# A change to a kernel

A Trainium2 kernel in Tile. Each change is traced through the code before it is run; then its result is given, and at the end why.

## The inputs

From the reference program:

~~~python
D_MODEL = 1024
BATCH = 1
SEQ = 2048
DEPTH = 2
DEC_BATCH = 8
DEC_SEQ = 16
PAST_LEN = 2048
CHUNK = 64
N_AB_LAYERS = (DEPTH + 1) // 2
N_POOL_LAYERS = DEPTH // 2
EPS = 1e-6
NEG_INF = -1e30
A_HEADS = 8
A_KV_HEADS = 2
A_HEAD_DIM = 64
A_WIDTH = A_HEADS * A_HEAD_DIM
A_KV_WIDTH = A_KV_HEADS * A_HEAD_DIM
WINDOW = 128
WINDOW_CHUNKS = WINDOW // CHUNK
B_HEADS = 4
B_HEAD_DIM = 128
B_WIDTH = B_HEADS * B_HEAD_DIM
CONV_W = 4
POOL_SIZES = (2, 4, 8, 16)
POOL_GROUPS = len(POOL_SIZES)
C_WIDTH = D_MODEL
C_GROUP = C_WIDTH // POOL_GROUPS
POOL_HIST = max(POOL_SIZES) - 1
AB_WIDTHS = (A_WIDTH, A_KV_WIDTH, A_KV_WIDTH, A_WIDTH, 3 * B_WIDTH, B_WIDTH, B_HEADS, B_HEADS)
AB_IN = sum(AB_WIDTHS)
kernel_name = 'hybrid_swa_deltanet_pool_stream_step'
_drawn_inputs = setup_inputs
def setup_inputs(seed: int = 0) -> dict:
    key = jax.random.key(seed)
    ks = jax.random.split(key, 24)
    f32 = jnp.float32
    na, npl = N_AB_LAYERS, N_POOL_LAYERS
    def nrm(k, shape, s):
        return jax.random.normal(k, shape, f32) * s
    dt = jnp.exp(jax.random.uniform(ks[12], (na, B_HEADS), f32, math.log(1e-3), math.log(1e-1)))
    dt_bias = dt + jnp.log(-jnp.expm1(-dt))
    return {
        'x_prompt': nrm(ks[0], (BATCH, SEQ, D_MODEL), 1.0),
        'x_sample': nrm(ks[1], (DEC_BATCH, DEC_SEQ, D_MODEL), 1.0),
        'cache_a_k': nrm(ks[2], (na, DEC_BATCH, WINDOW, A_KV_HEADS, A_HEAD_DIM), 1.0),
        'cache_a_v': nrm(ks[3], (na, DEC_BATCH, WINDOW, A_KV_HEADS, A_HEAD_DIM), 1.0),
        'state_b_s': nrm(ks[4], (na, DEC_BATCH, B_HEADS, B_HEAD_DIM, B_HEAD_DIM), 0.1),
        'state_b_conv': nrm(ks[5], (na, DEC_BATCH, CONV_W - 1, 3 * B_WIDTH), 1.0),
        'state_c_pool': nrm(ks[6], (npl, DEC_BATCH, POOL_HIST, C_WIDTH), 1.0),
        'norm_ab': 1.0 + nrm(ks[7], (na, D_MODEL), 0.02),
        'w_in_ab': nrm(ks[8], (na, D_MODEL, AB_IN), D_MODEL ** -0.5),
        'q_norm_a': 1.0 + nrm(ks[9], (na, A_HEAD_DIM), 0.02),
        'k_norm_a': 1.0 + nrm(ks[10], (na, A_HEAD_DIM), 0.02),
        'sinks_a': nrm(ks[11], (na, A_HEADS), 0.5),
        'conv_b': nrm(ks[13], (na, CONV_W, 3 * B_WIDTH), CONV_W ** -0.5),
        'a_log_b': jnp.log(jax.random.uniform(ks[14], (na, B_HEADS), f32, 1.0, 16.0)),
        'dt_bias_b': dt_bias,
        'o_norm_b': 1.0 + nrm(ks[15], (na, B_HEAD_DIM), 0.02),
        'w_out_ab': nrm(ks[16], (na, A_WIDTH + B_WIDTH, D_MODEL), (A_WIDTH + B_WIDTH) ** -0.5),
        'norm_c': 1.0 + nrm(ks[17], (npl, D_MODEL), 0.02),
        'w_in_c': nrm(ks[18], (npl, D_MODEL, 2 * C_WIDTH), D_MODEL ** -0.5),
        'w_grp_c': nrm(ks[19], (npl, POOL_GROUPS, C_GROUP, C_GROUP), C_GROUP ** -0.5),
        'scale_c': 1.0 + nrm(ks[20], (npl, C_WIDTH), 0.1),
        'w_out_c': nrm(ks[21], (npl, C_WIDTH, D_MODEL), C_WIDTH ** -0.5),
    }
def setup_inputs(seed=0):
    import zlib
    import numpy as np
    out = dict(_drawn_inputs(seed))
    spreads = {}
    factors = {'q_norm_a': 49.665, 'sinks_a': 200.0, 'o_norm_b': 6.621, 'norm_c': 2.866}
    for name, (base, spread) in spreads.items():
        noise = np.random.default_rng([zlib.crc32(name.encode()), seed]).standard_normal(out[name].shape)
        drawn = base * np.exp(spread * noise) if base else spread * noise
        out[name] = jnp.asarray(drawn.astype(out[name].dtype))
    for name, factor in factors.items():
        out[name] = (out[name] * factor).astype(out[name].dtype)
    return out
~~~

## The kernel

This version passes the check below. Parts that the changes do not touch are left out, as marked.

~~~python
from contextlib import ExitStack
import concourse.bass as bass
import concourse.tile as tile
from concourse import bass_utils, mybir
from concourse._compat import with_exitstack
F32 = mybir.dt.float32
F32R = mybir.dt.float32r
AF = mybir.ActivationFunctionType
ALU = mybir.AluOpType
AX = mybir.AxisListType
PSUM = bass.MemoryType.PSUM
DRAM = bass.MemoryType.DRAM
P = 128
# ... lines 14 to 16 left out
NBAT = 8
DSEQ = 16
HA = 8
HB = 4
EPS = 1e-6
POOLS = (2, 4, 8, 16)
HIST = 15
C_Q, C_K, C_G, C_B, C_BG, C_BA = 0, 512, 768, 1280, 2816, 3328
GROUPS = [(0, 4, True), (4, 4, False), (8, 4, False), (12, 4, False)]
NBMAX = 5
TMAX = NBMAX * P
NT = 2
NWB = 3
# ... lines 30 to 43 stand in the diff
    same = i // DSEQ == j // DSEQ
# ... lines 45 to 54 stand in the diff
        slope = 2.0 ** -(np.repeat(SAMPLE_HEADS[jp], DSEQ) + 1.0)
        old = np.abs(q[:, None] + 128 - np.arange(P)[None, :])
        new = np.abs(q[:, None] - np.arange(DSEQ)[None, :])
        b = -slope[:, None] * np.concatenate([old, new, new], axis=1)
        b[0:64, P + DSEQ:] = -1.0e30
        b[64:, P:P + DSEQ] = -1.0e30
        cols.append(b)
    t["biass"] = np.concatenate(cols, axis=1)
    t["wcnt"] = np.concatenate([np.tile(w / np.minimum(np.arange(HIST) + 1.0, w), (P, 1)) for w in POOLS], axis=1)
    return np.concatenate([np.asarray(t[n], np.float32) for n, _ in TABS], axis=1)
def weight_plan():
    import numpy as np
    plan = []
    def add(part, cut):
        plan.append((part, cut))
    def cols(name, c):
        return lambda w: w[name][:, c].reshape(KT, P, len(c)).transpose(1, 0, 2)
    def rows(name, k0, c0):
        return lambda w: w[name].reshape(KT, P, D)[k0:k0 + 4, :, c0:c0 + 256].transpose(1, 0, 2)
    def k_half(name, k0, c):
        return lambda w: w[name].reshape(KT, P, -1)[k0:k0 + 4][:, :, c].transpose(1, 0, 2)
    def out_rows(pr, c0):
        def cut(w):
            a = w["out"][0:512].reshape(2, 4, 64, D)[:, 2 * pr:2 * pr + 2, :, c0:c0 + 256]
            b = w["out"][512:].reshape(4, P, D)[2 * pr:2 * pr + 2, :, c0:c0 + 256]
            return np.concatenate([a.transpose(0, 2, 1, 3).reshape(P, 2, 256), b.transpose(1, 0, 2)], axis=1)
        return cut
    def grp(gi):
        return lambda w: w["grp"][gi].reshape(2, P, 256).transpose(1, 0, 2)
    def span(c0, n):
        return np.arange(c0, c0 + n)
# ... lines 86 to 88 left out
    def queries(pr):
# ... lines 90 to 92 left out
        c = np.concatenate([span(C_Q + 256 * g + P * pr, P) for g in range(2)])
        for k in range(2):
            add("A", k_half("in", 4 * k, c))
    for k in range(2):
        add("A", k_half("in", 4 * k, np.concatenate([span(C_K, 256), span(C_BA, 8)])))
# ... lines 98 to 100 left out
    for pr in range(2):
        for h in (2 * pr, 2 * pr + 1):
            add("G", cols("in", span(C_BG + P * h, P)))
        for j in (2 * pr, 2 * pr + 1):
            add("G", cols("in", np.concatenate([span(C_G + 256 * g + 64 * j, 64) for g in range(2)])))
# ... lines 106 to 113 left out
    for hf in range(2):
        for c in range(4):
            add("O", rows("out_c", 4 * hf, 256 * c))
    return plan
W_SHAPE = {"B": (8, P), "G": (8, P), "C": (8, P), "O": (4, 256), "W": (2, 256), "A": (4, 256)}
W_FIRST = (4, 264)
VECS = [("g_ab", KT), ("g_c", KT), ("scale", KT), ("o_norm", 1), ("q_norm", 1), ("taps", 48), ("k_norm", 64), ("k_col", 1),
        ("dt_bias", HB), ("a_log", HB), ("sinkp", 8), ("sinks_s", 2)]
NVEC = sum(w for _, w in VECS)
NTOK = SEQ + NBAT * DSEQ
def layout(inp):
    import numpy as np
# ... lines 126 to 132 stand in the diff
    out["xt"] = x.T.reshape(KT, P, NTOK).transpose(1, 0, 2)
    w = {"in": inp["w_in_ab"][0], "out": inp["w_out_ab"][0], "in_c": inp["w_in_c"][0],
# ... lines 135 to 148 stand in the diff
    out["cache_kt"] = ck.reshape(NBAT, P, P).transpose(2, 0, 1)
    out["cache_v"] = cv.reshape(NBAT, P, P).transpose(1, 0, 2)
    out["state_s"] = inp["state_b_s"][0].transpose(1, 2, 0, 3)
    out["state_conv"] = inp["state_b_conv"][0].reshape(NBAT, 3, 12, P).transpose(3, 2, 0, 1)
    out["state_pool"] = inp["state_c_pool"][0].reshape(NBAT, HIST, KT, P).transpose(3, 2, 0, 1)
    out["tables"] = shape_tables()
    return {n: np.ascontiguousarray(a) for n, a in out.items()}
OUTS = [("y", (NTOK, D)), ("p_ak", (P, P)), ("p_av", (P, P)), ("p_bs", (HB, P, P)), ("p_bconv", (P, 12, 3)),
        ("p_cpool", (P, KT, HIST)), ("s_ak", (P, P)), ("s_av", (P, P)), ("s_bs", (HB, P, NBAT, P)),
        ("s_bconv", (P, 12, NBAT, 3)), ("s_cpool", (P, KT, NBAT, HIST))]
def arrange(o):
    import numpy as np
    r = [o["y"][None, 0:SEQ], o["y"][SEQ:].reshape(NBAT, DSEQ, D),
         o["p_ak"].reshape(1, 1, P, 2, 64), o["p_av"].reshape(1, 1, P, 2, 64), o["p_bs"][None, None],
         o["p_bconv"].transpose(2, 1, 0).reshape(1, 1, 3, 1536),
         o["p_cpool"].transpose(2, 1, 0).reshape(1, 1, HIST, D),
         o["s_ak"].reshape(1, NBAT, DSEQ, 2, 64), o["s_av"].reshape(1, NBAT, DSEQ, 2, 64),
         o["s_bs"].transpose(2, 0, 1, 3)[None],
         o["s_bconv"].transpose(2, 3, 1, 0).reshape(1, NBAT, 3, 1536),
         o["s_cpool"].transpose(2, 3, 1, 0).reshape(1, NBAT, HIST, D)]
    return tuple(np.ascontiguousarray(a) for a in r)
@with_exitstack
def hybrid_kernel(
    ctx: ExitStack,
    tc: tile.TileContext,
    x, xt, wts, vecs, cache_kt, cache_v, state_s, state_conv, state_pool, tables,
    y, p_ak, p_av, p_bs, p_bconv, p_cpool, s_ak, s_av, s_bs, s_bconv, s_cpool,
):
    nc = tc.nc
    V, S, G, T_, Q = nc.vector, nc.scalar, nc.gpsimd, nc.tensor, nc.sync
    cst = ctx.enter_context(tc.tile_pool(name="cst", bufs=1))
    wp = ctx.enter_context(tc.tile_pool(name="wp", bufs=2))
    sb = ctx.enter_context(tc.tile_pool(name="sb", bufs=2))
    ps = ctx.enter_context(tc.tile_pool(name="ps", bufs=2, space=PSUM))
    dr = ctx.enter_context(tc.tile_pool(name="dr", bufs=2, space=DRAM))
    uid = [0]
    def nm(t):
        uid[0] += 1
        return f"{t}_{uid[0]}"
    def const(shape, tag, dt=F32):
        return cst.tile(shape, dt, tag=tag, name=tag)
    def buf(shape, tag, bufs=2, dt=F32):
        return sb.tile(shape, dt, tag=tag, name=nm(tag), bufs=bufs)
    def psum(tag, shape=(P, 512)):
        return ps.tile(list(shape), F32, tag=tag, name=nm(tag))
    def bc(ap, n):
        return ap.unsqueeze(len(ap.shape)).to_broadcast(list(ap.shape) + [n])
    def bcm(ap, n):
        return ap.unsqueeze(1).to_broadcast([ap.shape[0], n] + list(ap.shape[1:]))
    def f32(ap):
        return ap.bitcast(F32)
    mm = T_.matmul
# ... lines 201 to 205 left out
    def slot(shape, dt=F32):
        size = 1
        for s in shape[1:]:
            size *= s
        while True:
            if size <= SMALL and free_small:
                tag = free_small.pop(0)
                break
            if free_big:
                tag = free_big.pop(0)
                break
            if not progress():
                raise RuntimeError("no slot: " + ", ".join(v[2] for v in held.values()))
        v = sb.tile(list(shape), dt, tag=tag, name=nm(tag), bufs=1)
        held[id(v)] = (tag, v, str(shape))
        return v
    def room(k):
        while len(free_big) + len(free_small) < k:
            yield None
    def drop(*vs):
        for v in vs:
            tag = held.pop(id(v))[0]
            (free_big if tag[0] == "B" else free_small).append(tag)
# ... lines 229 to 231 left out
    class Job:
        def __init__(self, gen, t):
            self.gen, self.t, self.alive, self.busy, self.wait = gen, t, True, False, False
        def step(self):
# ... lines 236 to 244 left out
            self.wait = d is None
            self.t += 0.64 if d is None else d
    def start(gen, us=0.0):
# ... lines 248 to 253 left out
    def tick(us):
        now[0] += us
        while pend and pend[0][0] <= now[0]:
            pend.pop(0)[1]()
        for j in list(jobs):
            while j.alive and not j.busy and j.t <= now[0]:
# ... lines 260 to 270 left out
    def finish(*js):
        for j in js:
            while j is not None and j.alive:
# ... lines 274 to 278 left out
    def flush():
        while pend:
# ... lines 281 to 283 left out
    def worker():
        while True:
            while not queue:
                yield None
            running[0] = True
            yield from queue.pop(0)
            running[0] = False
    work = start(worker())
    def drain():
        while queue or running[0]:
            if work.busy:
                raise RuntimeError("the queue waits for itself")
# ... lines 296 to 310 stand in the diff
    XL = const([P, KT * TMAX], "XL", F32R)
    plan = []
    o = 0
    for i, (part, _) in enumerate(weight_plan()):
        shp = list(W_FIRST if i < 2 else W_SHAPE[part])
        size = P * shp[0] * shp[1]
        plan.append((shp, wts[o:o + size].rearrange("(p k n) -> p k n", p=P, k=shp[0]), SHARE[part]))
        o += size
    nw = len(plan)
    plan = plan * len(GROUPS)
    ready = {}
    early = []
    wpos = [0, 0]
    kept = [dr.tile([P, 2] + plan[i][0], F32, tag=f"wk{i}", name=f"wk{i}", bufs=1) for i in range(nw)]
    stores = []
    def w_prep(n):
        shp, src, share = plan[n]
        if n >= nw:
            both = wp.tile([P, 2] + shp, F32R, tag="w", name=nm("w"), bufs=NWB)
            Q.dma_start(f32(both), kept[n % nw])
            ready[n] = (both[:, 0], both[:, 1])
            return
        if n < 2:
# ... lines 334 to 340 stand in the diff
        S.copy(hi, st)
        m = shp[0] * share // 8
# ... lines 343 to 350 stand in the diff
        if len(stores) > 1 or n == nw - 1:
            for dst, v in stores.pop(0):
                Q.dma_start(dst, v)
        if n == nw - 1:
            for dst, v in stores.pop(0):
                Q.dma_start(dst, v)
        ready[n] = (hi, lo)
    def weight_ahead(n):
        while wpos[1] <= min(n, len(plan) - 1):
            w_prep(wpos[1])
            wpos[1] += 1
    def weight():
# ... lines 363 to 366 left out
    def rsqrt_pool(out, in_, n):
        G.tensor_tensor(out, in_, nhalf[:, 0:n], op=ALU.pow)
    def dims(gix):
        _, npb, samp = GROUPS[gix]
        nb = npb + (1 if samp else 0)
        return nb, nb * P
    def operand(gix):
        n = dims(gix)[1]
        return (XH[:, 0:KT * n].rearrange("p (k t) -> p k t", k=KT),
                XL[:, 0:KT * n].rearrange("p (k t) -> p k t", k=KT))
    def token(gix, b):
        p0, npb, _ = GROUPS[gix]
        return P * (p0 + b) if b < npb else SEQ
    def load_x(gix, b):
        v = slot([P, D])
        t = token(gix, b)
        Q.dma_start(v, x[t:t + P, :])
# ... lines 384 to 390 left out
    def inv_rms(ss, m):
# ... lines 392 to 394 left out
        rs = buf([P, 4], "rs", 4)
        rsqrt_pool(rs[:, 0:m], ms[:, 0:m], m)
        return rs
    def norm_rows(x, o):
        ss = buf([P, 4, 2], "ss", 4)
        squares(x, ss[:, 0, :])
        rs = inv_rms(ss, 1)
        S.mul(o[:, 0:512], x[:, 0:512], rs[:, 0:1])
        V.tensor_scalar_mul(o[:, 512:D], x[:, 512:D], rs[:, 0:1])
    def norm_cols(xs, b0, gain, xh, xl):
        w = P * len(xs)
        t0 = P * b0
        for k in range(KT):
            pt = psum("tp")
# ... lines 409 to 414 left out
    def norm_input(gix, chunks, spare):
        xh, xl = operand(gix)
        for b0, b1 in chunks:
# ... lines 418 to 436 left out
            drop(*xs)
            rs = inv_rms(ss, m)
            yield NRM
            pt = psum("tp")
            for i in range(m):
                T_.transpose(pt[:, P * i:P * i + P], rs[:, i:i + 1].to_broadcast([P, P]), ident)
            rr = slot([P, w])
            S.copy(rr, pt[:, 0:w])
            yield 0.6
            for k in range(KT):
# ... lines 447 to 449 left out
                S.copy(hi, c)
                (G if k % 2 else V).tensor_tensor(xl[:, k, t0:t0 + w], c, f32(hi), op=ALU.subtract)
                yield 0.64
            drop(rr, *cols)
    def first_rows(blocks):
        xs = [load_x(0, b) for b in blocks]
        yield 0.0
        for b, v in zip(blocks, xs):
            norm_rows(v, v)
            yield 0.0
            yield from norm_cols([v], b, g_ab, *operand(0))
            drop(v)
    norm_job = start(norm_input(0, [(0, 2)], 0))
    norm_job.step()
    Q.dma_start(first, tables[:, 0:FIRST])
    vec = const([P, NVEC], "vec")
    Q.dma_start(vec, vecs)
    vcol = {}
    o = 0
    for name, w in VECS:
        vcol[name] = vec[:, o:o + w]
        o += w
    g_ab, g_c, gk_r, gk_c, dtb, sinkp2, sinks_s = (
        vcol[k] for k in ("g_ab", "g_c", "k_norm", "k_col", "dt_bias", "sinkp", "sinks_s"))
    weight_ahead(0)
    norm_job.step()
    weight_ahead(2)
# ... lines 477 to 483 stand in the diff
    V.tensor_scalar_mul(sc_h, vcol["scale"], 0.5)
    on_h = const([P, 1], "on_h")
    V.tensor_scalar_mul(on_h, vcol["o_norm"], 0.5)
    gq8 = const([P, 1], "gq8")
    V.tensor_scalar_mul(gq8, vcol["q_norm"], 0.125)
    nega = const([P, HB], "nega")
    S.activation(nega, vcol["a_log"], AF.Exp)
    V.tensor_scalar_mul(nega, nega, -1.0)
    taps = const([P, 12, 4], "taps")
    V.tensor_scalar_mul(taps.rearrange("p m j -> p (m j)"), vcol["taps"], 0.5)
    nsinkp2 = const([P, 8], "nsinkp2")
    V.tensor_scalar_mul(nsinkp2, sinkp2, -1.0)
    nsinks_s = const([P, 2], "nsinks_s")
    V.tensor_scalar_mul(nsinks_s, sinks_s, -1.0)
    m_le_r = const([P, P], "m_le_r", F32R)
    V.tensor_copy(m_le_r, m_le)
    hconv = const([P, 12, 3], "hconv")
    G.memset(hconv, 0.0)
    hpool = const([P, KT, HIST], "hpool")
    G.memset(hpool, 0.0)
    Sst = []
    for h in range(HB):
        s0 = const([P, P], f"S{h}")
        G.memset(s0, 0.0)
# ... lines 508 to 515 stand in the diff
        p0, npb, samp = GROUPS[gix]
        nb, n = dims(gix)
        Tp = npb * P
        last = gix == len(GROUPS) - 1
        srow = slice(Tp, Tp + P)
        xh, xl = operand(gix)
        pieces = [(0, 320), (320, 640)] if n == 640 else [(0, n)]
        banks = [(b, min(b + 3, nb)) for b in range(0, nb, 3)] if nb > 4 else [(0, nb)]
        def rows(dram, b):
            t = token(gix, b)
            return dram[t:t + P, :]
        def proj_fm(w=None, parts=None):
            wh, wl = w or weight()
            for t0, t1 in parts or pieces:
                pp = psum("pj")
# ... lines 531 to 540 left out
        def silu2(dst, pp):
            S.activation(dst, pp, AF.Tanh, scale=0.5)
            V.scalar_tensor_tensor(dst, dst, 1.0, pp, op0=ALU.add, op1=ALU.mult)
        def split_pair(a):
            h = slot([P, 2, TMAX], F32R)
            lo = slot([P, 2, TMAX], F32R)
            for i in range(2):
                S.copy(h[:, i, 0:n], a[:, i, 0:n])
                (G if i else V).tensor_tensor(lo[:, i, 0:n], a[:, i, 0:n], f32(h[:, i, 0:n]), op=ALU.subtract)
            drop(a)
            return [(h[:, i, 0:n], lo[:, i, 0:n]) for i in range(2)], [h, lo]
        def out_half(ops, y1, done=None):
            steps = [(0,), (1,), (2,), (3,)] if done is None else [(0,), (1,), (2, 3)]
            for cs in steps:
                ws = [weight() for _ in cs]
                for b in range(nb):
                    tk = slice(P * b, P * b + P)
# ... lines 558 to 638 left out
        def conv(m, dst, then, parts=None):
# ... lines 640 to 643 left out
            if samp:
                cs = slot([P, NBAT, 19])
# ... lines 646 to 689 left out
        st = {}
        def b_keys(pr, between=None):
# ... lines 692 to 700 left out
            def system(e):
# ... lines 702 to 709 left out
                for b0, b1 in banks:
                    pk = psum("sc")
                    for c in range(b0, b1):
                        tk = slice(P * c, P * c + P)
# ... lines 714 to 745 left out
            cs = [conv(4 + 2 * pr + e, kT[:, e, 0:n], system(e), between and halves) for e in range(2)]
# ... lines 747 to 759 left out
        def b_inverse(pr):
# ... lines 761 to 819 left out
            for e in range(2):
                c0, c1 = e * nb, (e + 1) * nb
# ... lines 822 to 828 left out
            for e in range(2):
                c0, c1 = e * nb, (e + 1) * nb
# ... lines 831 to 839 left out
        def b_queries(pr):
# ... lines 841 to 844 left out
            def scores(e):
# ... lines 846 to 856 left out
                for b0, b1 in banks:
                    pq = psum("sc")
                    w = P * (b1 - b0)
                    for c in range(b0, b1):
                        tk = slice(P * c, P * c + P)
# ... lines 862 to 900 left out
        def b_recur(pr):
# ... lines 902 to 915 left out
            def rest(e, c, ks, qs_ap):
# ... lines 917 to 919 left out
                qs = buf([P, P], "qs", 2)
# ... lines 921 to 933 left out
            for c in range(npb):
                kds, rq, pv_ = [], [], []
                for e in range(2):
                    tk = slice(P * c, P * c + P)
# ... lines 938 to 959 left out
            if samp:
                c = npb
                for e in range(2):
# ... lines 963 to 980 left out
                    p3 = psum("tp")
# ... lines 982 to 984 left out
                    r, qs = rest(e, c, p3[:, 0:P], p3[:, P:2 * P])
# ... lines 986 to 999 left out
                    Q.dma_start(s_bs[h], sin)
                    drop(sin)
                    yield 0.6
            for e in range(2):
                so2 = so2s[e]
                V.scalar_tensor_tensor(so2[:, 0:nb], so2[:, 0:nb], 1.0 / P, ssqs[e][:, 0:nb],
                                       op0=ALU.mult, op1=ALU.add)
                ro = buf([P, NBMAX], "ro", 2)
                rsqrt_pool(ro[:, 0:nb], so2[:, 0:nb], nb)
                o3 = O[:, e, 0:n].rearrange("p (c v) -> p c v", v=P)
                G.tensor_tensor(o3, o3, bc(ro[:, 0:nb], P), op=ALU.mult)
            drop(kT, XT, *qas)
            yield 0.6
        def b_gated(pr, e, gt):
            a = st["o", pr][:, e, :]
            for b0, b1 in banks:
                po = psum("tp")
                for c in range(b0, b1):
                    T_.transpose(po[:, P * (c - b0):P * (c - b0) + P], a[:, P * c:P * c + P], ident)
                tk = slice(P * b0, P * b1)
                V.scalar_tensor_tensor(a[:, tk], po[:, 0:P * (b1 - b0)], on_h, gt[:, tk],
                                       op0=ALU.mult, op1=ALU.mult)
        def a_gated(jp, j, gt, t0, t1):
            a = st["att", jp][:, j, t0:t1]
            V.scalar_tensor_tensor(a, a, 0.5, gt, op0=ALU.mult, op1=ALU.mult)
        def tok_major(N=256):
            w0 = weight()
            w1 = weight()
            for b in range(nb):
                pp = psum("pj")
                tk = slice(P * b, P * b + P)
                for k in range(KT):
                    wh, wl = (w0, w1)[k // 4]
                    mm(pp[:, 0:N], xh[:, k, tk], wh[:, k % 4, :], start=(k == 0), stop=False)
                    mm(pp[:, 0:N], xh[:, k, tk], wl[:, k % 4, :], start=False, stop=False)
                    mm(pp[:, 0:N], xl[:, k, tk], wh[:, k % 4, :], start=False, stop=(k == KT - 1))
                    if k % 2 and k < KT - 1:
                        tick(0.64)
                yield b, pp[:, 0:N]
                tick(0.64)
        def head_norm(z3, m):
            ss = buf([P, 4], "ssa", 2)
            junk = buf([P, 4, 64], "jka", 1)
            S.activation(junk[:, 0:m, :], z3, AF.Square)
            V.tensor_reduce(ss[:, 0:m], junk[:, 0:m, :], op=ALU.add, axis=AX.X)
            V.tensor_scalar(ss[:, 0:m], ss[:, 0:m], 1.0 / 64, EPS, op0=ALU.mult, op1=ALU.add)
# ... lines 1046 to 1104 stand in the diff
                st["A", jp] = start(a_attend(jp), 0.6)
            defer(DEF + 0.1, end)
        def soft(sP, mx, nsink, sink, k, nk):
            mn = buf([P, 4], "mn", 4)
            V.scalar_tensor_tensor(mn[:, 0:k], mx[:, 0:k], -1.0, nsink, op0=ALU.mult, op1=ALU.min)
            den = buf([P, 4], "den", 4)
            for i in range(k):
                S.activation(sP[:, i, 0:nk], sP[:, i, 0:nk], AF.Exp, bias=mn[:, i:i + 1],
                             accum_out=den[:, i:i + 1])
            es = buf([P, 4], "es", 4)
            V.tensor_tensor(es[:, 0:k], sink, mn[:, 0:k], op=ALU.add)
            S.activation(es[:, 0:k], es[:, 0:k], AF.Exp)
            V.tensor_tensor(den[:, 0:k], den[:, 0:k], es[:, 0:k], op=ALU.add)
            V.reciprocal(den[:, 0:k], den[:, 0:k])
# ... lines 1119 to 1174 stand in the diff
                mx = buf([P, 4], "mx", 4)
                for ip in range(2):
                    psc = psum("sc")
                    for i in (2 * ip, 2 * ip + 1):
# ... lines 1179 to 1186 stand in the diff
                                           accum_out=mx[:, ip:ip + 1])
                soft(sP, mx, nsinks_s[:, jp:jp + 1].to_broadcast([P, 2]),
                     sinks_s[:, jp:jp + 1].to_broadcast([P, 2]), 2, NKS)
                yield
# ... lines 1191 to 1197 stand in the diff
                    pz = buf([P, P], "kd", 2)
                    G.memset(pz, 0.0)
# ... lines 1200 to 1206 stand in the diff
                po = psum("sc")
                for g in range(2):
                    gs = slice(64 * g, 64 * g + 64)
                    for i in range(4):
# ... lines 1211 to 1217 stand in the diff
                    S.copy(A[:, j, o:o + 64].rearrange("p (b i) -> p b i", i=DSEQ),
                           po[:, 0:P].rearrange("p (b j i) -> p j b i", b=4, i=DSEQ)[:, j])
                yield
            def load_s(b0):
                kv = slot([P, 8, P])
# ... lines 1223 to 1231 stand in the diff
                if i + 1 < len(us):
                    next(us[i + 1])
                    yield ATT[1]
                next(u)
# ... lines 1236 to 1241 stand in the diff
                G.memset(qbd, 0.0)
                for g in range(2):
                    sl = slice(64 * g, 64 * g + 64)
                    for c in range(2):
# ... lines 1246 to 1252 stand in the diff
                    yield 2.5
                    for _ in unit_s(b0, qbd, kv):
# ... lines 1255 to 1262 stand in the diff
            next(ak)
        else:
            for _ in ak:
                pass
        for pr in range(2):
            b_keys(pr, ak if gix == pr == 0 else None)
            if gix == pr == 0:
                for hl in early:
                    drop(*hl)
            b_queries(pr)
            a_queries(pr)
        def gates_early(pr):
            for e in range(2):
                gt = buf([P, TMAX], "t", NT)
# ... lines 1277 to 1285 left out
        def gates(pr):
            gs = []
            for _ in range(2):
                gt = slot([P, 2, TMAX])
# ... lines 1290 to 1292 left out
                gs.append(gt)
            return gs
        def gated(pr, gs):
            for e in range(2):
                b_gated(pr, e, gs[0][:, e, :])
                yield 0.6
                a_gated(pr, e, gs[1][:, e, 0:n], 0, n)
                yield 0.6
            drop(*gs)
        def split_branch(pr, ops, used):
            for key in ("att", "o"):
                o, u = split_pair(st[key, pr])
# ... lines 1305 to 1312 left out
        gs = gates(1)
# ... lines 1314 to 1365 left out
        for gi in range(4):
# ... lines 1367 to 1373 left out
            for d in range(2):
# ... lines 1375 to 1378 left out
                us = None
                if samp:
                    prw = buf([P, NBAT, HIST], "kd", 2)
                    Q.dma_start(prw, state_pool[:, ut])
                    us = us2[:, NBAT * d:NBAT * d + NBAT, :]
# ... lines 1384 to 1390 left out
            for d, w, parts in seq:
                ut, ub, us = 2 * gi + d, ubs[d], uss[d]
# ... lines 1393 to 1399 left out
                def pooled(gi=gi, d=d, ut=ut, ub=ub, us=us, us2=us2, plh=plh, pll=pll):
                    pl = slot([P, TMAX])
# ... lines 1402 to 1463 left out
    for gix in range(len(GROUPS)):
        norm_job = group(gix, norm_job)
def kernel(**inputs):
# ... lines 1467 to 1471 left out
    for name, a in layout({n: np.asarray(a) for n, a in inputs.items()}).items():
        arrays[f"in_{name}"] = a
        args.append(nc.dram_tensor(f"in_{name}", a.shape, mybir.dt.from_np(a.dtype), kind="ExternalInput").ap())
    for name, shape in OUTS:
        args.append(nc.dram_tensor(f"out_{name}", shape, F32, kind="ExternalOutput").ap())
# ... lines 1477 to 1480 left out
~~~

## The check

Each version is built for the chip and then run in the instruction-level simulator with its race detector on. The run must end, and the outputs must be finite and agree with the reference within bounds. A version can fail by a data race, a semaphore race, a deadlock, NaN or inf, wrong values, a read of memory that it has not written, or a refusal by the build. The simulator fills memory that was never written with NaN and refuses most reads of bytes that still belong to an earlier tile. Tile gives a tile its slot at its first write; tiles of one tag take their slots in the order in which the code first writes them, while other ready work may be reordered; a deadlock over slots is found when the kernel is built. The race detector takes semaphore waits and drains, with what follows from them, as order. Queue order serves between TensorE's matmuls and transposes, except in the row-tile case below; on another engine it does not order a compute instruction's write after an earlier compute instruction's read, whatever the distance. It also counts as data races, when nothing orders them, two engines on one PSUM bank and 32-partition quadrant, reads included; two matmuls from different row tiles of one tiling mode into one bank and quadrant; and two Pool instructions in which different Q7 cores both read or both write the same 16 partitions, the cores being counted from each operand's start partition. A wait on an engine's compute instruction covers its earlier compute instructions. Most reads of SBUF or PSUM bytes last written under another tensor's name are refused, padding included.

## Change 1, to the kernel above

~~~diff
--- before.py
+++ after.py
@@ -30,14 +30,15 @@
 DEF, VAL, SCO, SYS = 7.0, 1.8, 1.2, (1.8, 1.8)
 XTW = 5.0
 NRM = 2.6
-INV, REC, ATT = 0.6, 1.5, (1.2, 1.8, 1.2, 1.2)
+INV, REC, ATT = 0.6, 1.5, (2.4, 2.4, 1.2, 1.2)
 SHARE = {"A": 5, "B": 5, "G": 5, "C": 5, "W": 4, "O": 6}
 NKS = P + 2 * DSEQ
 SAMPLE_HEADS = [[4 * g + 2 * jp + j for _ in range(2) for g in range(2) for j in range(2)] for jp in range(2)]
 TABS = [("ident", P), ("nhalf", 16), ("m_le", P), ("m_gt", P), ("ones", P), ("m_le_s", P), ("m_gt_s", P),
-        ("bmask", NBAT), ("bias", 4 * 192), ("biass", 2 * NKS), ("wcnt", 4 * HIST)]
+        ("bmask", NBAT), ("biass", 2 * NKS), ("wcnt", 4 * HIST), ("bias", 8 * 256)]
 FIRST = P + 16
 NTAB = sum(w for _, w in TABS)
+NCON = NTAB - 8 * 256
 def shape_tables():
     import numpy as np
     i, j = np.arange(P)[:, None], np.arange(P)[None, :]
@@ -45,10 +46,11 @@
     t = {"ident": i == j, "nhalf": np.full((P, 16), -0.5), "ones": np.ones((P, P)),
          "m_le": i <= j, "m_gt": i > j, "m_le_s": (i <= j) & same, "m_gt_s": (i > j) & same,
          "bmask": i // DSEQ == np.arange(NBAT)[None, :]}
-    q, k = np.arange(P) % 64, np.arange(192)
-    dist = np.abs(q[:, None] + 128 - k[None, :])
-    t["bias"] = np.concatenate([-(2.0 ** -(4 * (m % 2) + 2 * (m // 2) + np.arange(P) // 64 + 1.0))[:, None] * dist
-                                for m in range(4)], axis=1)
+    q, k = np.arange(P)[:, None], np.arange(256)[None, :]
+    seen = (k // 64 >= q // 64) & (k // 64 <= q // 64 + 2)
+    dist = np.abs(q + P - k)
+    t["bias"] = np.concatenate([np.where(seen, -(2.0 ** -(4.0 * g + 2 * jp + j + 1)) * dist, -1.0e30)
+                                for jp in range(2) for g in range(2) for j in range(2)], axis=1)
     q = np.arange(P) % DSEQ
     cols = []
     for jp in range(2):
@@ -126,7 +128,7 @@
     def col(a):
         return a.reshape(-1, P).T
     def row(a):
-        return np.broadcast_to(a, (P, a.size))
+        return np.broadcast_to(a.reshape(1, -1), (P, a.size))
     out = {}
     x = np.concatenate([inp["x_prompt"][0], inp["x_sample"].reshape(NBAT * DSEQ, D)])
     out["x"] = x
@@ -135,14 +137,13 @@
          "grp": inp["w_grp_c"][0], "out_c": inp["w_out_c"][0]}
     out["wts"] = np.concatenate([np.ascontiguousarray(cut(w)).reshape(-1) for _, cut in weight_plan()])
     sinks = inp["sinks_a"][0]
-    heads = sinks.reshape(2, 2, 2)
-    sp = [np.repeat(heads[:, jp, :], 64, axis=1).T for jp in range(2)]
+    heads = sinks.reshape(2, 2, 2).transpose(1, 0, 2)
     v = {"g_ab": col(inp["norm_ab"]), "g_c": col(inp["norm_c"]), "scale": col(inp["scale_c"]),
          "o_norm": col(inp["o_norm_b"]), "q_norm": col(np.concatenate([inp["q_norm_a"]] * 2)),
          "taps": inp["conv_b"][0].reshape(4, 12, P).transpose(2, 1, 0).reshape(P, 48),
          "k_norm": row(inp["k_norm_a"][0]),
          "k_col": col(np.concatenate([inp["k_norm_a"]] * 2)), "dt_bias": row(inp["dt_bias_b"][0]), "a_log": row(inp["a_log_b"][0]),
-         "sinkp": np.concatenate([sp[0], sp[0], sp[1], sp[1]], axis=1),
+         "sinkp": row(heads),
          "sinks_s": np.stack([np.repeat(sinks[h], DSEQ) for h in SAMPLE_HEADS], axis=1)}
     out["vecs"] = np.concatenate([v[n] for n, _ in VECS], axis=1)
     ck, cv = inp["cache_a_k"][0], inp["cache_a_v"][0]
@@ -296,15 +297,14 @@
             work.step()
     tabs = {}
     first = const([P, FIRST], "first")
-    others = const([P, NTAB - FIRST], "others")
+    others = const([P, NCON - FIRST], "others")
     o = 0
-    for name, w in TABS:
+    for name, w in TABS[:-1]:
         tabs[name] = first[:, o:o + w] if o < FIRST else others[:, o - FIRST:o - FIRST + w]
         o += w
     ident, nhalf, ones = tabs["ident"], tabs["nhalf"], tabs["ones"]
     m_le, m_gt, m_le_s, m_gt_s = (tabs[k] for k in ("m_le", "m_gt", "m_le_s", "m_gt_s"))
     bmask = tabs["bmask"]
-    bias = tabs["bias"].rearrange("p (k t) -> p k t", k=4)
     biass = tabs["biass"].rearrange("p (k t) -> p k t", k=2)
     wcnt = tabs["wcnt"].rearrange("p (g t) -> p g t", g=4)
     XH = const([P, KT * TMAX], "XH", F32R)
@@ -334,7 +334,7 @@
             st, hi, lo = (slot([P] + shp, dt) for dt in (F32, F32R, F32R))
             early.append((hi, lo))
         else:
-            st = wp.tile([P] + shp, F32, tag="wst", name=nm("wst"), bufs=2)
+            st = slot([P] + shp)
             both = wp.tile([P, 2] + shp, F32R, tag="w", name=nm("w"), bufs=NWB)
             hi, lo = both[:, 0], both[:, 1]
         Q.dma_start(st, src)
@@ -343,8 +343,8 @@
         for eng, a, b in ((V, m, shp[0]), (G, 0, m)):
             if a < b:
                 eng.tensor_tensor(lo[:, a:b], st[:, a:b], f32(hi[:, a:b]), op=ALU.subtract)
+        drop(st)
         if n < 2:
-            drop(st)
             stores.append([(kept[n][:, 0], f32(hi)), (kept[n][:, 1], f32(lo))])
         else:
             stores.append([(kept[n], f32(both))])
@@ -477,7 +477,7 @@
     norm_job2 = start(first_rows([2, 3, 4]))
     norm_job2.step()
     finish(norm_job)
-    Q.dma_start(others, tables[:, FIRST:NTAB])
+    Q.dma_start(others, tables[:, FIRST:NCON])
     weight_ahead(3)
     finish(norm_job2)
     sc_h = const([P, KT], "sc_h")
@@ -508,8 +508,8 @@
         Sst.append(s0)
     XA = const([P, 2 * NBMAX, 64], "XA")
     G.memset(XA, 0.0)
-    kcar = const([P, P], "kcar")
-    vcar = const([P, P], "vcar")
+    KH, KL = (const([P, 2, 5 * P], t, F32R) for t in ("KH", "KL"))
+    VH, VL = (const([P, 5, P], t, F32R) for t in ("VH", "VL"))
     cvs = const([P, 12, NBAT, 3], "cvs")
     Q.dma_start(cvs, state_conv)
     def group(gix, norm_job):
@@ -1046,59 +1046,88 @@
             rs = buf([P, 4], "rsa", 2)
             rsqrt_pool(rs[:, 0:m], ss[:, 0:m], m)
             G.tensor_tensor(z3, z3, bc(rs[:, 0:m], 64), op=ALU.mult)
+        def dup(z):
+            return z.unsqueeze(1).to_broadcast([P, 2, 64])
         def a_keys():
-            kx = buf([P, P + TMAX], "kx", 1)
-            v2e = buf([P, NBMAX + 1, P], "v2e", 1)
-            v2o = buf([P, NBMAX, P], "v2o", 1)
             if gix:
-                G.tensor_copy(kx[:, 0:P], kcar)
-                G.tensor_copy(v2e[:, 0, :], vcar)
+                for t in (KH, KL):
+                    G.tensor_copy(t[:, :, 0:P], t[:, :, 4 * P:5 * P])
+                for t in (VH, VL):
+                    G.tensor_copy(t[:, 0, :], t[:, 4, :])
+            kxs = vs = None
+            if samp:
+                kxs, vs = buf([P, P], "kxs", 1), buf([P, P], "vs", 1)
             zs = slot([P, nb, 256])
             for b, pp in tok_major(264):
                 z = zs[:, b, :]
+                keep = (s_ak, s_av) if b >= npb else (p_ak, p_av) if last and b == npb - 1 else None
                 S.copy(zb[:, 8 * b:8 * b + 8], pp[:, 256:264])
                 S.copy(z[:, 0:P], pp[:, 0:P])
-                S.copy(v2e[:, b + 1, :], pp[:, P:2 * P])
+                if b >= npb:
+                    S.copy(vs, pp[:, P:2 * P])
+                    Q.dma_start(keep[1], vs)
+                else:
+                    S.copy(VH[:, b + 1, :], pp[:, P:2 * P])
+                    V.tensor_tensor(VL[:, b + 1, :], pp[:, P:2 * P], f32(VH[:, b + 1, :]), op=ALU.subtract)
+                    if keep:
+                        S.copy(z[:, P:2 * P], pp[:, P:2 * P])
+                        Q.dma_start(keep[1], z[:, P:2 * P])
                 if b == nb - 1:
                     queue.insert(0, decays())
                 k3 = z[:, 0:P].rearrange("p (h d) -> p h d", d=64)
                 head_norm(k3, 2)
-                def kcols(z=z, b=b):
+                def kcols(z=z, b=b, k3=k3, keep=keep):
                     pt = psum("tp")
-                    T_.transpose(pt[:, 0:P], z[:, 0:P], ident)
-                    V.tensor_scalar_mul(kx[:, P + P * b:2 * P + P * b], pt[:, 0:P], gk_c)
-                    keep = (s_ak, s_av) if b >= npb else (p_ak, p_av) if last and b == npb - 1 else None
+                    if b >= npb:
+                        T_.transpose(pt[:, 0:P], z[:, 0:P], ident)
+                        V.tensor_scalar_mul(kxs, pt[:, 0:P], gk_c)
+                    else:
+                        for g in range(2):
+                            T_.transpose(pt[:, P * g:P * g + P], dup(z[:, 64 * g:64 * g + 64]), ident)
+                        p3 = pt[:, 0:2 * P].rearrange("p (g t) -> p g t", g=2)
+                        tk = slice(P + P * b, 2 * P + P * b)
+                        S.mul(KH[:, :, tk], p3, gk_c)
+                        V.scalar_tensor_tensor(KL[:, :, tk], p3, gk_c, f32(KH[:, :, tk]), op0=ALU.mult,
+                                               op1=ALU.subtract)
                     if keep:
-                        k3 = z[:, 0:P].rearrange("p (h d) -> p h d", d=64)
                         V.tensor_tensor(k3, k3, bcm(gk_r, 2), op=ALU.mult)
                         Q.dma_start(keep[0], z[:, 0:P])
-                        Q.dma_start(keep[1], v2e[:, b + 1, :])
                 defer(DEF, kcols)
                 yield
-            m0 = 0 if gix else 1
-            Q.dma_start(v2o[0:64, m0:npb + 1, :], v2e[64:128, m0:npb + 1, :])
-            Q.dma_start(v2o[64:128, 0:npb, :], v2e[0:64, 1:npb + 1, :])
-            G.tensor_copy(vcar, v2e[:, npb, :])
             def end():
                 drop(zs)
-                G.tensor_copy(kcar, kx[:, Tp:Tp + P])
             defer(DEF + 0.1, end)
-            st["a"] = (kx, v2e, v2o)
+            st["a"] = (kxs, vs)
         def a_queries(jp):
-            qh = slot([P, 2 * NBMAX, 2, 64])
-            st["qh", jp] = qh
+            qs = [slot([P, 2, Tp], F32R) for _ in range(2)]
+            qh = slot([P, 2, 2, 64]) if samp else None
+            st["qh", jp] = (qs, qh)
             zs = slot([P, nb, 256])
             for b, pp in tok_major():
                 z = zs[:, b, :]
-                S.copy(z.rearrange("p (j g d) -> p g j d", j=2, d=64),
-                       pp.rearrange("p (g j d) -> p g j d", g=2, d=64))
+                if b >= npb:
+                    S.copy(z.rearrange("p (j g d) -> p g j d", j=2, d=64),
+                           pp.rearrange("p (g j d) -> p g j d", g=2, d=64))
+                else:
+                    S.copy(z, pp)
                 head_norm(z.rearrange("p (h d) -> p h d", d=64), 4)
                 def qcols(z=z, b=b):
                     pt = psum("tp")
-                    for j in range(2):
-                        T_.transpose(pt[:, P * j:P * j + P], z[:, P * j:P * j + P], ident)
-                    S.mul(qh[:, 2 * b:2 * b + 2, :, :].rearrange("p c j q -> p j c q"),
-                          pt[:, 0:256].rearrange("p (j c q) -> p j c q", j=2, q=64), gq8)
+                    if b >= npb:
+                        for j in range(2):
+                            T_.transpose(pt[:, P * j:P * j + P], z[:, P * j:P * j + P], ident)
+                        S.mul(qh.rearrange("p c j q -> p j c q"),
+                              pt[:, 0:256].rearrange("p (j c q) -> p j c q", j=2, q=64), gq8)
+                        return
+                    for i in range(4):
+                        T_.transpose(pt[:, P * i:P * i + P], dup(z[:, 64 * i:64 * i + 64]), ident)
+                    tk = slice(P * b, P * b + P)
+                    for g in range(2):
+                        p3 = pt[:, 256 * g:256 * g + 256].rearrange("p (j t) -> p j t", j=2)
+                        S.mul(qs[g][:, :, tk], p3, gq8)
+                        low = qs[g][64:128, :, tk]
+                        V.scalar_tensor_tensor(low, p3[64:128], gq8[64:128], f32(low), op0=ALU.mult,
+                                               op1=ALU.subtract)
                 defer(DEF, qcols)
             def end():
                 drop(zs)
@@ -1119,56 +1148,58 @@
             for i in range(k):
                 S.mul(sP[:, i, 0:nk], sP[:, i, 0:nk], den[:, i:i + 1])
         def a_attend(jp):
-            kx, v2e, v2o = st["a"]
-            qh = st["qh", jp]
+            kxs, vs = st["a"]
+            qs, qh = st["qh", jp]
+            yield from room(3)
             A = slot([P, 2, TMAX])
             st["att", jp] = A
-            def v2(i, K, g):
-                t = v2o if i % 2 else v2e
-                return t[0:K, i // 2, 64 * g:64 * g + 64]
-            def unit(cs):
-                wlo = max(0, P - 64 * (2 * p0 + cs[0]))
-                nk = 192 - wlo
-                k = 2 * len(cs)
-                sP = slot([P, 4, 192])
+            bias = slot([P, 4, 256])
+            o_b = NCON + 1024 * jp
+            Q.dma_start(bias.rearrange("p i k -> p (i k)"), tables[:, o_b:o_b + 1024])
+            def unit(m):
+                w0 = 0 if p0 + m else P
+                nk = 256 - w0
+                tk = slice(P * m, P * m + P)
+                sP = slot([P, 4, 256])
                 mx = buf([P, 4], "mx", 4)
-                for ic, c in enumerate(cs):
-                    e0 = 64 * c + wlo
-                    for g in range(2):
-                        pr_ = slice(64 * g, 64 * g + 64)
-                        psc = psum("sc")
-                        mm(psc[:, 0:nk], qh[pr_, c, :, :].rearrange("p j q -> p (j q)"), kx[pr_, e0:e0 + nk],
-                           start=True, stop=True)
-                        i = 2 * ic + g
-                        V.tensor_tensor_reduce(out=sP[:, i, 0:nk], in0=psc[:, 0:nk],
-                                               in1=bias[:, 2 * jp + g, wlo:192], scale=1.0, scalar=-3.0e38,
+                for g in range(2):
+                    psc = psum("sc")
+                    ks = slice(P * m + w0, P * m + 256)
+                    for j in range(2):
+                        o = psc[:, 256 * j:256 * j + nk]
+                        mm(o, qs[g][:, j, tk], KH[:, g, ks], start=True, stop=False)
+                        mm(o, qs[g][:, j, tk], KL[:, g, ks], start=False, stop=True)
+                    for j in range(2):
+                        i = 2 * g + j
+                        V.tensor_tensor_reduce(out=sP[:, i, 0:nk], in0=psc[:, 256 * j:256 * j + nk],
+                                               in1=bias[:, i, w0:256], scale=1.0, scalar=-3.0e38,
                                                op0=ALU.add, op1=ALU.max, accum_out=mx[:, i:i + 1])
-                soft(sP, mx, nsinkp2[:, 4 * jp:4 * jp + k], sinkp2[:, 4 * jp:4 * jp + k], k, nk)
+                soft(sP, mx, nsinkp2[:, 4 * jp:4 * jp + 4], sinkp2[:, 4 * jp:4 * jp + 4], 4, nk)
                 yield
                 pcs = []
-                off = 0
-                while off < nk:
-                    K = P if nk - off >= P else 64
+                for off in range(0, nk, P):
                     pt = psum("tp")
-                    for i in range(k):
-                        T_.transpose(pt[0:K, P * i:P * i + P], sP[:, i, off:off + K], ident)
-                    pT = buf([P, 4, P], "pT", 2)
-                    cp = V.tensor_copy if K == P else S.copy
-                    cp(pT[0:K, 0:k, :].rearrange("p i q -> p (i q)"), pt[0:K, 0:P * k])
-                    pcs.append((pT, K, off))
-                    off += K
+                    for i in range(4):
+                        T_.transpose(pt[:, P * i:P * i + P], sP[:, i, off:off + P], ident)
+                    ph = buf([P, 4, P], "pT", 4, F32R)
+                    pl = buf([P, 4, P], "pT", 4, F32R)
+                    S.copy(ph.rearrange("p i q -> p (i q)"), pt)
+                    V.tensor_tensor(pl.rearrange("p i q -> p (i q)"), pt, f32(ph).rearrange("p i q -> p (i q)"),
+                                    op=ALU.subtract)
+                    pcs.append((ph, pl, m + (w0 + off) // P))
                 drop(sP)
                 yield
                 po = psum("sc")
-                for ic, c in enumerate(cs):
-                    for g in range(2):
-                        for ip, (pT, K, off) in enumerate(pcs):
-                            mm(po[64 * g:64 * g + 64, P * ic:P * ic + P],
-                               v2((64 * c + wlo + off) // 64, K, g), pT[0:K, 2 * ic + g, :],
-                               start=(ip == 0), stop=(ip == len(pcs) - 1))
-                for j in range(2):
-                    S.copy(A[:, j, 64 * cs[0]:64 * cs[0] + 64 * len(cs)].rearrange("p (c q) -> p c q", q=64),
-                           po[:, 0:P * len(cs)].rearrange("p (c j q) -> p j c q", j=2, q=64)[:, j])
+                for g in range(2):
+                    o = po[:, 256 * g:256 * g + 256]
+                    for ip, (ph, pl, blk) in enumerate(pcs):
+                        hs, ls = (t[:, 2 * g:2 * g + 2, :].rearrange("p j q -> p (j q)") for t in (ph, pl))
+                        mm(o, VH[:, blk, :], hs, start=(ip == 0), stop=False)
+                        mm(o, VH[:, blk, :], ls, start=False, stop=False)
+                        mm(o, VL[:, blk, :], hs, start=False, stop=(ip == len(pcs) - 1))
+                for g in range(2):
+                    sl = slice(64 * g, 64 * g + 64)
+                    S.copy(A[sl, :, tk], po[sl, 256 * g:256 * g + 256].rearrange("p (j q) -> p j q", j=2))
                 yield
             def unit_s(b0, qbd, kv):
                 sP = slot([P, 4, 192])
@@ -1179,8 +1210,8 @@
                         b = b0 + i
                         r0 = 64 * (i % 2)
                         mm(psc[r0:r0 + 64, 0:P], qbd[:, b, :], kv[:, i, :], start=True, stop=True)
-                        o = P + Tp + DSEQ * (b0 + 2 * ip)
-                        mm(psc[r0:r0 + 64, P:NKS], qbd[:, b, :], kx[:, o:o + 2 * DSEQ],
+                        o = DSEQ * (b0 + 2 * ip)
+                        mm(psc[r0:r0 + 64, P:NKS], qbd[:, b, :], kxs[:, o:o + 2 * DSEQ],
                            start=True, stop=True)
                     V.tensor_tensor_reduce(out=sP[:, ip, 0:NKS], in0=psc[:, 0:NKS], in1=biass[:, jp, :],
                                            scale=1.0, scalar=-3.0e38, op0=ALU.add, op1=ALU.max,
@@ -1191,7 +1222,7 @@
                 pt = psum("tp")
                 for ip in range(2):
                     T_.transpose(pt[:, P * ip:P * ip + P], sP[:, ip, 0:P], ident)
-                pT = buf([P, 4, P], "pT", 2)
+                pT = buf([P, 4, P], "pT", 4)
                 V.tensor_copy(pT[:, 0:2, :].rearrange("p i q -> p (i q)"), pt[:, 0:256])
                 pt = psum("tp")
                 for ip in range(2):
@@ -1200,7 +1231,7 @@
                     o = DSEQ * (b0 + 2 * ip)
                     V.tensor_copy(pz[:, o:o + 2 * DSEQ], sP[:, ip, P:NKS])
                     T_.transpose(pt[:, P * ip:P * ip + P], pz, ident)
-                pT2 = buf([P, 4, P], "pT", 2)
+                pT2 = buf([P, 4, P], "pT", 4)
                 S.copy(pT2[:, 0:2, :].rearrange("p i q -> p (i q)"), pt[:, 0:256])
                 drop(sP)
                 yield
@@ -1211,7 +1242,7 @@
                         c0 = 64 * (i % 2) + 32 * g
                         mm(po[gs, 32 * i:32 * i + 32], kv[:, 4 + i, gs], pT[:, i // 2, c0:c0 + 32],
                            start=True, stop=False)
-                        mm(po[gs, 32 * i:32 * i + 32], v2e[:, npb + 1, gs], pT2[:, i // 2, c0:c0 + 32],
+                        mm(po[gs, 32 * i:32 * i + 32], vs[:, gs], pT2[:, i // 2, c0:c0 + 32],
                            start=False, stop=True)
                 o = Tp + DSEQ * b0
                 for j in range(2):
@@ -1223,9 +1254,7 @@
                 for o, src in ((0, cache_kt), (4, cache_v)):
                     Q.dma_start(kv[:, o:o + 4, :], src[:, b0:b0 + 4, :])
                 return kv
-            units = [[0], [1]] if gix == 0 else []
-            units += [[c, c + 1] for c in range(2 if gix == 0 else 0, 2 * npb, 2)]
-            us = [unit(cs) for cs in units]
+            us = [unit(m) for m in range(npb)]
             next(us[0])
             yield ATT[0]
             for i, u in enumerate(us):
@@ -1236,6 +1265,7 @@
                 yield ATT[2]
                 next(u)
                 yield ATT[3]
+            drop(bias, *qs)
             if samp:
                 yield from room(4)
                 qbd = slot([P, NBAT, 64])
@@ -1246,7 +1276,7 @@
                         V.tensor_copy(
                             qbd[sl, 4 * c:4 * c + 4, 32 * g:32 * g + 32].rearrange(
                                 "p b (j i) -> p j b i", i=DSEQ),
-                            qh[sl, 2 * npb + c, :, :].rearrange("p j (b i) -> p j b i", i=DSEQ))
+                            qh[sl, c, :, :].rearrange("p j (b i) -> p j b i", i=DSEQ))
                 drop(qh)
                 for b0 in (0, 4):
                     kv = load_s(b0)
@@ -1255,8 +1285,6 @@
                         yield 1.8
                     drop(kv)
                 drop(qbd)
-            else:
-                drop(qh)
         ak = a_keys()
         if gix == 0:
             next(ak)
~~~

### Trace

1. Hunks in diff order.
- `ATT` becomes `(2.4, 2.4, 1.2, 1.2)`. In `TABS`, `bias` grows to 8*256 and moves last. `NCON` is new.
- `shape_tables`: masked `bias` of 128 queries by 256 keys for each head.
- `layout`: `row` flattens its argument, and `sinkp` becomes eight per-head columns.
- `others` stops at `NCON`, and the resident `bias` view goes.
- `w_prep`: `st` comes from `slot` instead of tag `wst`, and is dropped for every n.
- `kcar`, `vcar` go. `KH`, `KL` [P,2,640] and `VH`, `VL` [P,5,128], all F32R, arrive.
- `a_keys`, `a_queries`: hi/lo keys, values and queries. `kxs`, `vs`, `qh` serve only the sample block.
- `a_attend`: one unit per 128 queries, with `room(3)`, a `bias` slot and tag `pT` at 4 buffers. `unit_s` reads `kxs` and `vs`.

2. Table offsets. `for name, w in TABS[:-1]` covers everything up to `NCON = NTAB - 8 * 256`. `others` is NCON-FIRST wide and its DMA reads `tables[:, FIRST:NCON]`. For jp = 0 and 1, `o_b = NCON + 1024 * jp` reads NCON..NCON+1024 and NCON+1024..NTAB, in bounds. All of `bias` is written by the DMA before it is read.

3. Bias content. Key column k of unit m sits at position 128m-128+k relative to the group, so distance is q+128-k, as in `q + P - k`. The old unit let chunk c see chunks c-2..c. Query chunk q//64 is key chunk 2+q//64 here, so the visible chunks are q//64..q//64+2, which is `seen`. The order jp, g, j gives slope exponent 4g+2jp+j+1. The old expression with m = 2jp+g and p//64 = j gives the same.

4. Sinks. `sinks.reshape(2, 2, 2).transpose(1, 0, 2)` is (jp,g,j), and `row` makes it (P,8). Slice 4jp..4jp+4 indexed by `i = 2 * g + j` picks head 4g+2jp+j. Width 8 still matches `VECS`. The one-dimensional callers of `row` get the same array as before.

5. Space, per partition. Removed: bias 3072, `kcar` and `vcar` 1024, `wst` 2*4096 = 8192, `kx` 3072, `v2e` 3072, `v2o` 2560, total 20992. Added: `KH`/`KL` 10240, `VH`/`VL` 5120, `kxs`/`vs` 1024, two more `pT` 4096, total 20480. The sum falls by 512 bytes. Fit closes.

6. `w_prep` through `slot`. Shapes (8,128) and (4,256) hold 1024 elements, no more than an activation slot such as [P,2,640]. `drop(st)` comes after the hi and lo instructions are emitted, so the next tile of that tag is first written after those readers by Tile's release. Could `slot` enter `progress()` and step a job that calls `weight()`, so that `wpos[1]` advances twice? The printed `weight()` callers (`proj_fm`, `out_half`, `tok_major`) carry ticks in the main flow, and `a_attend` calls none. The body of `progress` is left out. No double advance is shown.

7. Can `st` form a slot cycle? Its readers wait for a `w` buffer, hence for matmuls of an earlier weight. Those matmuls need `pj`, which `S.copy(z, pp)` frees into `zs`, a slot taken before `tok_major` starts. They need nothing from a later holder of the `st` tag. The look-ahead depth in `weight` is left out, so this closes only for the printed chain.

8. Key columns, group 0 (npb 4, samp). b=0 writes `KH[:, :, 128:256]`, b=3 writes 512:640, and b=4 writes `kxs`. `VH[:, b + 1, :]` fills blocks 1..4. Block 0 is unwritten. Is it read? Unit 0 has p0+m = 0, so w0 = 128, nk = 128, `ks` = 128:256 and blk = 0+128//128 = 1. Unit 1 reads 128:384 with blk 1, 2. Unit 3 reads 384:640 with blk 3, 4. Block 0 is never read in group 0.

9. Group 1. `G.tensor_copy(t[:, :, 0:P], t[:, :, 4 * P:5 * P])` moves block 4 to block 0, and VH/VL do the same, before b=3 rewrites block 4. Unit 0 with p0 = 4 then reads blocks 0, 1. Both copies precede the new writes in the code, and Tile orders the overlapping accesses. The source of the last group is the same. Could an attend of group 0 still be untraced? Its output goes through `split_pair(st[key, pr])` in its own group, though the line that finishes the job is left out.

10. Stacked contraction. `dup` makes a transpose output whose rows 0:64 and 64:128 both hold head d. `KH` holds k_hi in both halves and `KL` holds k_lo in both. `qs` holds q_hi everywhere, then `low = qs[g][64:128, :, tk]` is overwritten with q*gq8 - q_hi. The K=128 sums are (q_hi+q_lo)k_hi and (q_hi+q_lo)k_lo, the complete product. `low`, `p3[64:128]` and `gq8[64:128]` all start at partition 64, and only one tensor input is in PSUM.

11. Is `dup` a legal transpose operand? It is [P,2,64] with a zero middle step, partition from dim 0, and 128 columns. The Trainium skill on SBUF gives operands further step/count pairs after the partition dimension. `rs[:, i:i + 1].to_broadcast([P, P])` shows a zero step accepted, but with two dimensions. Whether the builder compares shapes is not settled by any printed line, so a small build risk stays open.

12. Score banks. For g=0, j=0 writes columns 0:nk with start then stop, and then j=1 writes 256:256+nk. The second start clears bank bits (the Trainium skill on PSUM), but j=0's pair is already complete in TensorE order and its data stays. The V reads come after all four. The `po` groups for g=0, 1 are likewise sequential: 512 columns, one bank.

13. Shared-bank reads by two engines. In `qcols`, ScalarE's g=1 `S.mul` and VectorE's g=0 subtraction read one `tp` bank. Tile serializes different engines on a bank of one tensor, so this is no conflict. The pairs in `kcols`, in `VH`/`VL` and in `ph`/`pl` also have VectorE reading what ScalarE just wrote.

14. Softmax and values. Masked entries are near -1e30, every row has at least one visible key, and exp gives 0. `ph`+`pl` times `VH`, plus `ph` times `VL`, omits only low*low. Output rows are (g,d), and `A[sl, :, tk]` takes rows 64g.. from columns 256g.., with (j q) split correctly. No uninitialised column enters.

15. `pT` lifetimes. A unit takes at most 4 tiles in its second stage and consumes them in its third. The loop runs both stages of `u` before the next unit's second. Four buffers suffice. `unit_s` takes two.

16. Sample path. `kxs[:, o:o + 2 * DSEQ]` with o = 16(b0+2ip) reaches at most 96+32 = 128, in bounds. `vs` has the role of old `v2e[:, npb + 1]`. `qh[sl, c]` is written whole by `qcols` for b=4. `keep[1]` for the last prompt block reads `z[:, P:2 * P]`, copied just before it, and the later multiply touches only `k3`.

17. Slot count. Each jp holds two `qs`, a `bias` and `A`, where `qh` and `A` served before. `yield from room(3)` delays `A` until three slots are free, and `drop(bias, *qs)` returns them before the sample part takes `qbd` and `kv`. The slot totals are left out. A shortage would stop the build, and nothing printed shows one.

18. Weighing. Layout, masks, carries, bank groups and in-place splits all close. The riskiest new access is the read of the carried block, closed by the `w0 = 0 if p0 + m else P` guard and the copies at the head of `a_keys`. The remaining doubts are slot pressure first and the three-dimensional transpose operand second. The forecast is a pass.

Verdict before the run: it passes the check (chance of passing: 77 in 100).

### Result

The version was refused by the build.

~~~text
AssertionError: matmul: the stationary operand (lhsT) lowers to [[1280, 128], [0, 2], [1, 64]], which must be a [K, M] pattern with exactly one free dimension (got 3 dims including the partition dim); slice or rearrange lhsT so its free dims merge (the compiler back end: "RHS AP can only have one free dimension")
  line 647, in conv: for pp, t0, t1 in proj_fm(None, parts):
  line 537, in proj_fm: tick(0.00125 * w)
  line 258, in tick: pend.pop(0)[1]()
  line 1086, in kcols: T_.transpose(pt[:, P * g:P * g + P], dup(z[:, 64 * g:64 * g + 64]), ident)
~~~

## Trying a fix

Step 11 left this risk open: `[[1280, 128], [0, 2], [1, 64]]` is `dup` over `zs`, row 5*256, in `kcols`. Steps 0 and 1 cannot merge; `qcols` repeats the slip. Transposing each head to `pt` partitions 0 and 64 supplies both copies without SBUF, as `po[gs, ...]` places outputs.

~~~diff
--- before.py
+++ after.py
@@ -1047,6 +1047,7 @@
             rsqrt_pool(rs[:, 0:m], ss[:, 0:m], m)
             G.tensor_tensor(z3, z3, bc(rs[:, 0:m], 64), op=ALU.mult)
-        def dup(z):
-            return z.unsqueeze(1).to_broadcast([P, 2, 64])
+        def twice(o, z):
+            for r0 in (0, 64):
+                T_.transpose(o[r0:r0 + 64], z, ident)
         def a_keys():
             if gix:
@@ -1084,5 +1085,5 @@
                     else:
                         for g in range(2):
-                            T_.transpose(pt[:, P * g:P * g + P], dup(z[:, 64 * g:64 * g + 64]), ident)
+                            twice(pt[:, P * g:P * g + P], z[:, 64 * g:64 * g + 64])
                         p3 = pt[:, 0:2 * P].rearrange("p (g t) -> p g t", g=2)
                         tk = slice(P + P * b, 2 * P + P * b)
@@ -1121,5 +1122,5 @@
                         return
                     for i in range(4):
-                        T_.transpose(pt[:, P * i:P * i + P], dup(z[:, 64 * i:64 * i + 64]), ident)
+                        twice(pt[:, P * i:P * i + P], z[:, 64 * i:64 * i + 64])
                     tk = slice(P * b, P * b + P)
                     for g in range(2):
~~~

Each stationary operand is now 128 partitions by 64 adjacent columns, one free dimension, and both halves of `pt` are written before they are read. Both transposes use all 128 input rows, so no second row tile appears, and nothing accumulates. SBUF totals stay put; transposes per prompt block rise from 2 to 4 and from 4 to 8. A transpose output at partition 64 has only a matmul precedent. Slot pressure in `a_attend`, hidden until now, weighs more. Chance of passing: 72 in 100.

The patched version was refused by the build.

~~~text
DOES NOT COMPILE: (Matmult: I-555)Source Kernel "kernel:"File "kernel.py",line 1051 [INTERNAL_ERROR] [NCC_IBIR151] PSUM partition on transpose matrix multiplication outputs must be 0, got partition 64 instead!
[cut]
~~~

### A second try, on top of the first

The operand fault is gone and its cause was right, but the patch fell short: it introduced the new refusal. `twice` calls `T_.transpose` with `o[r0:r0 + 64]`, and for `r0` = 64 the output starts at PSUM partition 64, the number in NCC_IBIR151; a transpose output must start at 0. The printed outputs at 64, such as `po[gs, ...]` and `psc[r0:r0 + 64, 0:P]`, come from plain `mm` calls, so they were no precedent for transpose mode. This repair fills rows 64:128 without that mode. An fp32 `mm` with `z` stationary and `ident` moving gives z.T @ I, the same layout. Both halves should take it: `low` subtracts a high part made from its own half, and the halves must hold equal values for the split to add up. `twice` serves both `kcols` and `qcols`.

~~~diff
--- before.py
+++ after.py
@@ -1049,5 +1049,5 @@
         def twice(o, z):
             for r0 in (0, 64):
-                T_.transpose(o[r0:r0 + 64], z, ident)
+                mm(o[r0:r0 + 64], z, ident, start=True, stop=True)
         def a_keys():
             if gix:
~~~

The calls now match `psc[r0:r0 + 64, 0:P]` in kind: fp32, 128 contraction rows, 64 output partitions at 0 or 64. Each output starts and stops in one matmul, so bits cleared in the bank harm no sum. Products with 0 and 1 add at most fp32 rounding, equal in both halves. SBUF totals do not change. What remains is whatever the two build refusals hid, such as a race in the new attention. Chance of passing: 77 in 100.

The patched version passed the check.

The run confirms that matmuls against `ident` fill both halves of `pt` and that the attention behind them passes; the patched version was not run on a chip. The patch cures the fault and keeps the whole change. It gives up transpose mode for the key and query columns of the prompt blocks, with twice the TensorE calls there, and relies on fp32 products within the check's bounds. The `kcols` and `qcols` calls were never tested apart. No further place shows the slip.

## Why change 1 failed

Outside DoubleRow mode, TensorE's stationary operand, as lowered, may have only one free dimension. The rule comes from the message, and the Trainium skill's TensorE page makes a transpose's data operand the stationary one, `out = in.T @ identity`. These two free dims merge only if the outer step equals the inner count times the inner step, here 64, and the repeat has an outer step of 0. Before the change these lines passed plain slices of 128 adjacent columns.

The first try met a second rule, also from the build: the output of a transpose must start at PSUM partition 0. A plain fp32 matmul with 64 output partitions, as here, is free to start its output at partition 64.

On a chip. The build refuses this version, so no program exists and nothing reaches a chip.

The trace in hindsight. Step 11 went wrong. It asked the right question, "Is `dup` a legal transpose operand?", then leaned on the SBUF page's step/count pairs for operands in general, which do not show that TensorE's stationary operand may have more than one free dim. It noticed that `rs[:, i:i + 1].to_broadcast([P, P])` has only two dimensions, but asked whether shapes are compared, not whether the free dims merge. Every printed transpose in the passing kernel has a data operand with one free dim, so the new form had no precedent.

Step 18 then ranked this doubt second, behind slot pressure, and forecast a pass. The patched version passed without any change to the slots.

Step 17 undercounts the slots: when `samp` holds, `a_queries` also takes `qh`, and `a_attend` keeps it beside `bias`, `A` and the two `qs`. The byte sums of step 5 recount correctly.

To carry over. When a change feeds a broadcast or rearranged view to a transpose or matmul as the stationary operand, write out its step/count pairs and check that the free dims merge into one. A one-dim zero-step broadcast elsewhere is no precedent for a repeated block, and a matmul output at partition 64 is none for a transpose output there.
